# A change to a kernel

A Trainium2 kernel in Tile. Each change is traced through the code before it is run; then its result is given, and at the end why.

## The inputs

From the reference program:

~~~python
D_MODEL = 1024
BATCH = 1
SEQ = 512
DEPTH = 1
HEAD_DIM = 64
NSA_HEADS = 8
NSA_KV_GROUPS = 2
NSA_GROUP = NSA_HEADS // NSA_KV_GROUPS
NSA_WIDTH = NSA_HEADS * HEAD_DIM
NSA_KV_WIDTH = NSA_KV_GROUPS * HEAD_DIM
CMP_BLOCK = 32
CMP_STRIDE = 16
CMP_SPAN = CMP_BLOCK // CMP_STRIDE
CMP_HIDDEN = 256
SLC_BLOCK = 64
SLC_RATIO = SLC_BLOCK // CMP_STRIDE
SLC_TOPK = 16
OVERLAP_W = (1, 2, 2, 2, 1)
WINDOW = 512
WIN_QBLOCK = 128
REL_BUCKETS = 32
REL_MAX_DIST = 128
RWKV_HEADS = 8
RWKV_WIDTH = RWKV_HEADS * HEAD_DIM
LORA_W = 64
LORA_A = 64
LORA_G = 128
GN_EPS = 64e-5
D_FF = 2816
CONV_WIDTH = 3
RMS_EPS = 1e-6
NEG_INF = -1e30
FORCE = 1e9
RWKV_SIZES = (RWKV_WIDTH, RWKV_WIDTH, RWKV_WIDTH, LORA_W, LORA_A, LORA_G)
RWKV_IN_WIDTH = sum(RWKV_SIZES)
RWKV_SPLITS = tuple(np.cumsum(RWKV_SIZES)[:-1].tolist())
IN_WIDTH = sum(IN_SIZES)
IN_SPLITS = tuple(np.cumsum(IN_SIZES)[:-1].tolist())
kernel_name = 'hybrid_nsa_rwkv7_convffn'
~~~

The reference program's inputs, by name, type and shape:

~~~text
x: float32 [1, 512, 1024]
attn_norm_g: float32 [1, 1024]
w_in: float32 [1, 1024, 5144]
rel_bias: float32 [32, 8]
q_norm_g: float32 [1, 64]
k_norm_g: float32 [1, 64]
cmp_pe_k: float32 [1, 32, 64]
cmp_w1_k: float32 [1, 2048, 256]
cmp_w2_k: float32 [1, 256, 64]
cmp_pe_v: float32 [1, 32, 64]
cmp_w1_v: float32 [1, 2048, 256]
cmp_w2_v: float32 [1, 256, 64]
rwkv_mu: float32 [1, 1792]
rwkv_w0: float32 [1, 512]
rwkv_w2: float32 [1, 64, 512]
rwkv_a0: float32 [1, 512]
rwkv_a2: float32 [1, 64, 512]
rwkv_g2: float32 [1, 128, 512]
rwkv_k_k: float32 [1, 512]
rwkv_k_a: float32 [1, 512]
rwkv_r_k: float32 [1, 8, 64]
rwkv_ln_g: float32 [1, 512]
rwkv_ln_b: float32 [1, 512]
w_proj_a: float32 [1, 512, 1024]
w_proj_b: float32 [1, 512, 1024]
w_out: float32 [1, 1024, 1024]
ffn_norm_g: float32 [1, 1024]
w_up: float32 [1, 1024, 5632]
conv_w: float32 [1, 3, 5632]
conv_b: float32 [1, 5632]
w_down: float32 [1, 2816, 1024]
~~~

## The kernel

This version passes the check below. Parts that the changes do not touch are left out, as marked.

~~~python
import math
from contextlib import ExitStack
import numpy as np
import concourse.bass as bass
import concourse.tile as tile
from concourse import mybir
from concourse._compat import with_exitstack
F32 = mybir.dt.float32
F32R = mybir.dt.float32r
AF = mybir.ActivationFunctionType
ALU = mybir.AluOpType
AX = mybir.AxisListType
PSUM = bass.MemoryType.PSUM
DRAM = bass.MemoryType.DRAM
S = 512
D = 1024
NT = S // 128
KT = D // 128
DH = 64
H = 8
NH2 = H // 2
C = 64
NCH = S // C
DFF = 2816
NF = DFF // 128
NCMP = 31
NEG = -1e30
NGB = 2
DECAY = math.exp(-0.5)
O_Q, O_KC, O_VC, O_KS, O_VS, O_KW, O_VW, O_GATE, O_RWKV, O_GA, O_GB = (
    0, 512, 640, 768, 896, 1024, 1152, 1280, 1304, 3096, 4120)
W_SW = O_RWKV - O_KS
ROWS = {}
# ... lines 34 to 39 left out
NROWS = _n
NR0 = ROWS["ffn_norm_g"][0]
DBG = {}
def consts_array():
    p = np.arange(128)
    q = np.arange(128)
    ident = np.eye(128)
    s, t = p[:, None] % C, q[None, :] % C
    mask = np.where(q[None, :] < C, s < t, s <= t)
    ones = (p[:, None] // DH) == (q[None, :] // DH)
    cmask = p[:, None] >= np.arange(32)[None, :] * 16 + 31
    return np.concatenate([ident, mask, ones, cmask], axis=1).astype(np.float32)
def onehot_array():
    def bucket(n):
        m = np.maximum(n, 1).astype(np.float32)
        ratio = np.log(m / np.float32(16)) / np.float32(math.log(8.0))
        large = np.minimum(16 + (ratio * np.float32(16)).astype(np.int32), 31)
        return np.where(n < 16, n, large)
    out = []
    for dist in (255 - np.arange(384), np.arange(384) - 127):
        oh = np.zeros((33, dist.size), np.float32)
        ok = dist >= 0
        oh[bucket(np.maximum(dist, 0)), np.arange(dist.size)] = ok
        oh[32] = ~ok
# ... lines 64 to 66 left out
def hybrid_block(ctx: ExitStack, tc: tile.TileContext, A: dict, out: bass.AP):
    nc = tc.nc
    v, sc, te = nc.vector, nc.scalar, nc.tensor
    def dbg(name, ap):
        if name in DBG:
            nc.sync.dma_start(DBG[name], ap)
    x_in = A["x"][0]
    w_in = A["w_in"][0]
    cp = ctx.enter_context(tc.tile_pool(name="const", bufs=1))
    ps = ctx.enter_context(tc.tile_pool(name="psum", bufs=1, space=PSUM))
    hp = ctx.enter_context(tc.tile_pool(name="hT", bufs=1))
    dp = ctx.enter_context(tc.tile_pool(name="dram", bufs=1, space=DRAM))
    wp = ctx.enter_context(tc.tile_pool(name="w", bufs=1))
    def pool(name, side="left"):
        cm = tc.tile_pool(name=name, bufs=1, side=side)
        return cm, cm.__enter__()
    def close(cm):
        cm.__exit__(None, None, None)
    def bank(tag, bufs, shape=(128, 512)):
        return ps.tile(list(shape), F32, name="ps_" + tag, tag=tag, bufs=bufs)
    def mmb():
        return bank("mm", 4)
    def pa():
        return bank("a", 2)
    def pb():
        return bank("b", 2)
    def mm(o, l, r, start, stop):
        te.matmul(o, lhsT=l, rhs=r, start=start, stop=stop)
    def act(o, i, f=AF.Copy, **kw):
        sc.activation(o, i, f, **kw)
    def tt(o, a, b, op):
        v.tensor_tensor(o, a, b, op=op)
    def ts(o, a, s1, s2, op0=ALU.mult, op1=ALU.add):
        if s2 is None:
            v.tensor_scalar(o, a, s1, None, op0=op0)
        else:
            v.tensor_scalar(o, a, s1, s2, op0=op0, op1=op1)
    def stt(o, a, s, b, op0=ALU.mult, op1=ALU.add):
        v.scalar_tensor_tensor(o, a, s, b, op0=op0, op1=op1)
    kc = cp.tile([128, 416], F32, name="kc")
    ident, mask, ones, cmask = kc[:, 0:128], kc[:, 128:256], kc[:, 256:384], kc[:, 384:416]
    prm = cp.tile([128, NROWS], F32, name="prm")
    cw = cp.tile([128, 4, 2 * NF], F32, name="cw")
    xp_cm, xp = pool("x")
    xt = xp.tile([128, NT, D], F32, name="xt")
    one = xp.tile([128, 1], F32, name="one")
    v.memset(one, 1.0)
    act(one, one, AF.Sqrt)
    pr0 = xp.tile([8, 128], F32, name="pr0")
# ... lines 116 to 119 left out
    pra = xp.tile([NR0, 128], F32, name="pra")
# ... lines 121 to 126 left out
    ang = cp.tile([128, 8], F32, name="ang")
    pt = pa()
    te.transpose(pt[:, 0:8], pr0, ident[0:8, 0:8])
    v.tensor_copy(ang, pt[:, 0:8])
    def col(name, i=0):
        r0, n = ROWS[name]
        return prm[:, r0 + i:r0 + i + 1]
    def cols(name):
        r0, n = ROWS[name]
        return prm[:, r0:r0 + n]
    def rstd(ap, n, eps=1e-6, tag=""):
        p, w = ap.shape
        m, y = (cp.tile([128, 32], F32, name=k, tag=k + tag, bufs=2)[0:p, 0:w] for k in ("rs_m", "rs_y"))
        ts(m, ap, 1.0 / n, eps)
        act(ap, m, AF.Sqrt)
        v.reciprocal(ap, ap)
        tt(y, ap, ap, ALU.mult)
        tt(y, y, m, ALU.mult)
        ts(y, y, -0.5, 1.5)
        tt(ap, ap, y, ALU.mult)
    def square_sums(ss, h, xt, t, hf):
        cs = slice(512 * hf, 512 * hf + 512)
        act(h[:, cs], xt[:, t, cs], AF.Square, accum_out=ss[:, t, hf:hf + 1])
    def norm_transpose(xt, gcols, hh, hl, ss, hs):
        for t in range(NT):
            r = ss[:, t, 0:1]
            tt(r, r, ss[:, t, 1:2], ALU.add)
            rstd(r, D)
            ts(hs[t], xt[:, t], r, None)
        for k in range(KT):
            pt = mmb() if k < 4 else pa() if k < 6 else pb()
            for t in range(NT):
                te.transpose(pt[:, 128 * t:128 * t + 128], hs[t][:, 128 * k:128 * k + 128], ident)
            act(hh[:, k], pt, AF.Copy, scale=gcols[:, k:k + 1])
            stt(hl[:, k], pt, gcols[:, k:k + 1], hh[:, k].bitcast(F32), ALU.mult, ALU.subtract)
    def norm_tiles(pool_):
        return (cp.tile([128, NT, 2], F32, name="ss", tag="ss"),
                [pool_.tile([128, D], F32, name="h", tag="h", bufs=NT) for _ in range(NT)])
    hh = hp.tile([128, KT, S], F32R, name="hh", tag="hh")
    hl = hp.tile([128, KT, S], F32R, name="hl", tag="hl")
    ss, hs = norm_tiles(xp)
    for t in range(NT):
        for hf in range(2):
            square_sums(ss, hs[t], xt, t, hf)
    norm_transpose(xt, ang, hh, hl, ss, hs)
    pt = mmb()
    te.transpose(pt[:, 0:NR0], pra, ident[0:NR0, 0:NR0])
    v.tensor_copy(prm[:, 0:NR0], pt[:, 0:NR0])
    omm = cp.tile([128, 14], F32, name="omm")
    ts(omm, cols("rwkv_mu"), -1.0, 1.0)
    w0h = cp.tile([128, 4], F32, name="w0h")
    ts(w0h, cols("rwkv_w0"), 0.5, None)
    a0h = cp.tile([128, 4], F32, name="a0h")
    ts(a0h, cols("rwkv_a0"), 0.5, None)
    oma = cp.tile([128, 4], F32, name="oma")
    ts(oma, cols("rwkv_k_a"), -1.0, 1.0)
    dbg("hh", hh.bitcast(F32))
    dbg("hl", hl.bitcast(F32))
    close(xp_cm)
    def weight_tiles():
        def cols(w, o, kt=KT, eng=v):
            return w[:, o:o + 128], kt, 128, eng
        def rows(w, o, n, kt=KT, eng=v):
            step = 1024 // n
            for k0 in range(0, kt, step):
                kn = min(step, kt - k0)
                yield w[128 * k0:128 * (k0 + kn), o:o + n], kn, n, eng
        pool_ = nc.gpsimd
        yield cols(w_in, O_RWKV + 1536, eng=pool_)
        yield cols(w_in, O_RWKV + 1664, eng=pool_)
        for p in range(NH2):
            for o in (512, 0, 1024):
                yield cols(w_in, O_RWKV + o + 128 * p)
        for a in range(2):
            yield cols(w_in, O_KC + 128 * a, eng=pool_)
        yield from rows(w_in, O_Q, 512, eng=pool_)
        yield from rows(w_in, O_KS, 256, eng=pool_)
        yield from rows(w_in, O_KW, 280, eng=pool_)
        for m in range(KT):
            yield cols(w_in, O_GA + 128 * m, eng=pool_)
        for m in range(NGB):
            yield cols(w_in, O_GB + 128 * m, eng=pool_)
        for m in range(KT):
            if m + NGB < KT:
                yield cols(w_in, O_GB + 128 * (m + NGB), eng=pool_)
            yield cols(A["w_proj_b"][0], 128 * m, NH2, eng=pool_)
        for m in range(KT):
            yield cols(A["w_proj_a"][0], 128 * m, NH2)
        for hf in range(2):
            yield from rows(A["w_out"][0], 512 * hf, 512)
        for f in range(NF):
            yield cols(A["w_up"][0], DFF + 128 * f)
            yield cols(A["w_up"][0], 128 * f)
        for hf in range(2):
            yield from rows(A["w_down"][0], 512 * hf, 512, NF)
    wtiles = weight_tiles()
    ahead = []
    def wload():
        nxt = next(wtiles, None)
        if nxt is not None:
            src, kt, n, eng = nxt
            raw = wp.tile([128, kt, n], F32, name="raw", tag="raw", bufs=3)
            nc.sync.dma_start(raw, src.rearrange("(k p) n -> p k n", p=128))
            hi = wp.tile([128, kt, n], F32R, name="whi", tag="whi", bufs=2)
            act(hi, raw)
            lo = wp.tile([128, kt, n], F32R, name="wlo", tag="wlo", bufs=2)
            eng.tensor_tensor(lo, raw, hi.bitcast(F32), op=ALU.subtract)
            ahead.append((hi, lo))
    def wnext(kt, n):
        wload()
        hi, lo = ahead.pop(0)
        assert hi.shape == (128, kt, n) or list(hi.shape) == [128, kt, n]
        return hi, lo
    wload()
    def run(g):
        while True:
            try:
                next(g)
            except StopIteration as e:
                return e.value
    def dense_fm_g(xh, xl, kt=KT):
        hi, lo = wnext(kt, 128)
        p = mmb()
        for k in range(kt):
            mm(p, hi[:, k], xh[:, k], k == 0, False)
            mm(p, hi[:, k], xl[:, k], False, False)
            if 4 * k == 3 * kt - 4:
                yield
        for k in range(kt):
            mm(p, lo[:, k], xh[:, k], False, k == kt - 1)
        return p
    def dense_fm(xh, xl, kt=KT):
        return run(dense_fm_g(xh, xl, kt))
    gp_cm, gp = pool("tb", "right")
    rp_cm, rp = pool("rwkv", "right")
    mp_cm, mp = pool("mixl")
    tp_cm, tp = pool("rtmp")
    AR = mp.tile([128, NH2, NCH, 2, C], F32, name="AR", tag="AR")
    AB = rp.tile([128, NCH, NH2, 2, 128], F32, name="AB")
    BKT = rp.tile([128, NCH, NH2, 2, DH], F32, name="BKT")
    UV = rp.tile([128, NCH, NH2, 2, DH], F32, name="UV")
    BO = gp.tile([128, 4, S], F32, name="BO", tag="BO")
    PC = rp.tile([128, NH2, NCH], F32, name="PC")
    sg = gp.tile([128, S], F32, name="sg", tag="sg")
    g2 = gp.tile([128, 512], F32, name="g2", tag="g2")
    scanm = tp.tile([128, NCH, C], F32, name="scanm")
    v.memset(scanm, 1.0)
    v.memset(scanm[:, :, 0:1], 0.0)
    wa = tp.tile([128, 512], F32, name="wa")
    nc.gpsimd.dma_start(wa[0:64], A["rwkv_w2"][0])
    nc.gpsimd.dma_start(wa[64:128], A["rwkv_a2"][0])
    nc.gpsimd.dma_start(g2, A["rwkv_g2"][0])
    def shift_mix(p, m, dst):
        mu = col("rwkv_mu", m)
        act(dst, p, AF.Copy, scale=omm[:, m:m + 1])
        stt(dst[:, 1:], p[:, :-1], mu, dst[:, 1:])
    def t2(name, bufs=1):
        return tp.tile([128, S], F32, name=name, tag=name, bufs=bufs)
    xw = t2("xw")
    shift_mix(dense_fm(hh, hl), 12, xw)
    act(xw[0:64], xw[0:64], AF.Tanh)
    shift_mix(dense_fm(hh, hl), 13, sg)
    act(sg, sg, AF.Tanh, scale=0.5)
    ts(sg, sg, 0.5, 0.5)
    prb = tp.tile([NROWS - NR0, 128], F32, name="prb")
    for name, (r0, n) in ROWS.items():
        if r0 >= NR0:
            r0 -= NR0
            src = A[name]
            if name.startswith("cmp_pe"):
                src = src.rearrange("l a d -> l (a d)")
            if n == 1:
                nc.gpsimd.dma_start(prb[r0:r0 + 1, 0:64], src)
                nc.gpsimd.dma_start(prb[r0:r0 + 1, 64:128], src)
            else:
                nc.gpsimd.dma_start(prb[r0:r0 + n], src[0].rearrange("(r p) -> r p", p=128))
    cr = tp.tile([88, 2, 128], F32, name="cr")
    nc.gpsimd.dma_start(cr[0:44, 0], A["conv_w"][0, 0].rearrange("(r p) -> r p", p=128))
    nc.gpsimd.dma_start(cr[44:88, 0], A["conv_w"][0, 1].rearrange("(r p) -> r p", p=128))
    nc.gpsimd.dma_start(cr[0:44, 1], A["conv_w"][0, 2].rearrange("(r p) -> r p", p=128))
    nc.gpsimd.dma_start(cr[44:88, 1], A["conv_b"][0].rearrange("(r p) -> r p", p=128))
    def chunks(ap):
        return ap.rearrange("p (c t) -> p c t", t=C)
    for p in range(NH2):
        cs = slice(128 * p, 128 * p + 128)
        if p == 1:
            rbx = tp.tile([33, 8], F32, name="rbx")
            v.memset(rbx[32:33], NEG)
            oh = tp.tile([33, 384], F32, name="oh")
            sc.dma_start(rbx[0:32], A["rel_bias"])
            sc.dma_start(oh, A["onehot"][:, 0:384])
            vb = tp.tile([8, 384], F32, name="vb")
            pt = pa()
            mm(pt[0:8, 0:384], rbx, oh[:, 0:384], True, True)
            v.tensor_copy(vb, pt[0:8, 0:384])
            vd = dp.tile([8, 128 * 385], F32, name="vd")
            sc.dma_start(vd.rearrange("h (i m) -> h i m", m=385)[:, :, 0:384], vb[:, None, :].to_broadcast([8, 128, 384]))
            pt = pa()
            te.transpose(pt[:, 0:NROWS - NR0], prb, ident[0:NROWS - NR0, 0:NROWS - NR0])
            v.tensor_copy(prm[:, NR0:NROWS], pt[:, 0:NROWS - NR0])
            qg8 = cp.tile([128, 1], F32, name="qg8")
            ts(qg8, col("q_norm_g"), 0.125, None)
            pt = pa()
            te.transpose(pt[:, 0:88], cr[:, 0], ident[0:88, 0:88])
            te.transpose(pt[:, 88:176], cr[:, 1], ident[0:88, 0:88])
            v.tensor_copy(cw.rearrange("p a f -> p (a f)"), pt[:, 0:176])
        zw = pa()
        mm(zw, wa[0:64, cs], xw[0:64], True, True)
        cl = t2("cl")
        act(cl, zw, AF.Tanh, scale=0.5, bias=w0h[:, p:p + 1])
        ts(cl, cl, -0.5 * DECAY, -0.5 * DECAY)
        cum = t2("cum")
        v.tensor_tensor_scan(out=cum, data0=scanm.rearrange("p c t -> p (c t)"), data1=cl, initial=0.0,
                             op0=ALU.mult, op1=ALU.add)
        ep = tp.tile([128, NCH, C + 1], F32, name="ep", tag="ep")
        v.memset(ep[:, :, 0:1], 1.0)
        act(ep[:, :, 1:], chunks(cum), AF.Exp)
        pi = t2("pi")
        act(pi, cum, AF.Exp, scale=-1.0)
        v.tensor_copy(PC[:, p, :, None], ep[:, :, C:C + 1])
        za = pa()
        mm(za, wa[64:128, cs], xw[64:128], True, True)
        aa = t2("aa")
        act(aa, za, AF.Tanh, scale=0.5, bias=a0h[:, p:p + 1])
        ts(aa, aa, 0.5, 0.5)
        kx = t2("kx")
        shift_mix(dense_fm(hh, hl), 4 + p, kx)
        rx = t2("rx")
        shift_mix(dense_fm(hh, hl), p, rx)
        vx = t2("vx")
        shift_mix(dense_fm(hh, hl), 8 + p, vx)
        kk = t2("kk")
        act(kk, kx, AF.Square, scale=col("rwkv_k_k", p))
        ss = pa()
        mm(ss, ones, kk, True, True)
        rn = t2("rn")
        ts(rn, ss, 1e-24, None, op0=ALU.max)
        act(rn, rn, AF.Ln)
        act(rn, rn, AF.Exp, scale=-0.5)
        stt(kk, kx, col("rwkv_k_k", p), rn, ALU.mult, ALU.mult)
        stt(AR[:, p, :, 0, :], chunks(kk), -1.0, ep[:, :, 0:C], ALU.mult, ALU.mult)
        tt(AR[:, p, :, 1, :], chunks(rx), ep[:, :, 1:], ALU.mult)
        bh = tp.tile([128, NCH, 3, C], F32, name="bh", tag="bh")
        tt(kk, kk, aa, ALU.mult)
        tt(bh[:, :, 0, :], chunks(kk), chunks(pi), ALU.mult)
        v.tensor_copy(bh[64:128, :, 2, :], bh[64:128, :, 0, :])
        ts(aa, aa, col("rwkv_k_a", p), oma[:, p:p + 1])
        tt(kx, kx, aa, ALU.mult)
        tt(bh[:, :, 1, :], chunks(kx), chunks(pi), ALU.mult)
        tv = t2("tv")
        stt(tv, rx, col("rwkv_r_k", p), kx, ALU.mult, ALU.mult)
        bs = pa()
        mm(bs, ones, tv, True, True)
        tt(BO[:, p], bs, vx, ALU.mult)
        pt = pb()
        for i in range(4):
            te.transpose(pt[:, 128 * i:128 * i + 128], vx[:, 128 * i:128 * i + 128], ident)
        for r in range(2):
            for cc in range(2):
                act(UV[64 - 64 * r:128 - 64 * r, cc::2, p, r, :],
                    pt[64 * cc:64 * cc + 64].rearrange("p (c r d) -> p c r d", r=2, d=DH)[:, :, r, :])
        ptr = [pb(), pa()]
        for c in range(NCH):
            for r in range(2):
                rs = slice(64 * r, 64 * r + 64)
                te.transpose(ptr[r][:, 64 * c:64 * c + 64], bh[rs, c, r:r + 2].rearrange("p a t -> p (a t)"),
                             ident[rs, rs])
        for r in range(2):
            act(BKT[:, :, p, r, :], ptr[r].rearrange("p (c j) -> p c j", c=NCH))
        for c0 in range(0, NCH, 4):
            ptr = [pb(), pa()]
            for i in range(4):
                for r in range(2):
                    rs = slice(64 * r, 64 * r + 64)
                    mm(ptr[r][:, 128 * i:128 * i + 128], bh[rs, c0 + i, r:r + 2].rearrange("p a t -> p (a t)"),
                       AR[rs, p, c0 + i].rearrange("p a t -> p (a t)"), True, True)
            for r in range(2):
                tt(AB[:, c0:c0 + 4, p, r, :], ptr[r].rearrange("p (c t) -> p c t", c=4),
                   mask[:, None, :].to_broadcast([128, 4, 128]), ALU.mult)
    dbg("AR", AR)
    dbg("BO", BO)
    close(tp_cm)
    m2_cm, m2 = pool("mix2")
    cm_cm, cm = pool("cmp")
    tp_cm, tp = pool("rinv")
    ABq = [AB.rearrange("p c a r t -> p (c a) r t")[:, :, g, :] for g in range(2)]
    inv = tp.tile([128, 2, 32, 32], F32, name="inv", tag="inv")
    Nn, Tn = inv[:, 0], inv[:, 1]
    v.memset(Tn, 0.0)
    v.memset(Tn.rearrange("p t s -> p (t s)")[:, 0:1024:33], 1.0)
    for g in range(2):
        for b in range(2):
            r = 64 * g + 32 * b
            v.transpose(Nn[r:r + 32].rearrange("p t s -> p t s"),
                        ABq[g][r:r + 32, :, 32 * b:32 * b + 32].rearrange("p q t -> p t q"))
    for k in range(31):
        m, n = 31 - k, k + 1
        tm = tp.tile([128, 256], F32, name="Tm", tag="Tm")
        tmv = tm[:, 0:m * n].rearrange("p (t s) -> p t s", s=n)
        tt(tmv, Nn[:, k + 1:, k:k + 1].to_broadcast([128, m, n]),
           Tn[:, k:k + 1, 0:n].to_broadcast([128, m, n]), ALU.mult)
        tt(Tn[:, k + 1:, 0:n], Tn[:, k + 1:, 0:n], tmv, ALU.add)
    Y1 = tp.tile([128, 32, 32], F32, name="Y1", tag="Y1")
    for g in range(2):
        for b in range(2):
            r = 64 * g + 32 * b
            v.transpose(ABq[g][r:r + 32, :, 32 * b:32 * b + 32].rearrange("p q t -> p t q"), Tn[r:r + 32])
        v.transpose(Y1[64 * g:64 * g + 32].rearrange("p q s -> p s q"),
                    Tn[64 * g:64 * g + 32].rearrange("p t s -> p s t"))
    for q0 in range(0, 32, 16):
        qq = slice(q0, q0 + 16)
        ptr = [pa(), pb()]
        for i in range(16):
            for g in range(2):
                lo, hi = slice(64 * g, 64 * g + 32), slice(64 * g + 32, 64 * g + 64)
                mm(ptr[g][hi, 32 * i:32 * i + 32], ABq[g][lo, q0 + i, 32:64], Y1[lo, q0 + i], True, True)
        for g in range(2):
            hi = slice(64 * g + 32, 64 * g + 64)
            act(Y1[hi, qq].rearrange("p q s -> p (q s)"), ptr[g][hi])
        ptr = [pa(), pb()]
        for i in range(16):
            for g in range(2):
                lo, hi = slice(64 * g, 64 * g + 32), slice(64 * g + 32, 64 * g + 64)
                mm(ptr[g][lo, 32 * i:32 * i + 32], Y1[hi, q0 + i], ABq[g][hi, q0 + i, 32:64], True, True)
        for g in range(2):
            lo = slice(64 * g, 64 * g + 32)
            act(ABq[g][lo, qq, 32:64], ptr[g][lo].rearrange("p (q t) -> p q t", t=32))
    dbg("AB", AB)
    def dense_tok_g(n, xh, xl, kt=KT, between=None):
        banks = [mmb() for _ in range(NT)]
        step = 1024 // n
        tiles = [list(range(k0, min(k0 + step, kt))) for k0 in range(0, kt, step)]
        def passes(parts, ts_):
            for part in range(2):
                for ks, w in parts:
                    for i, k in enumerate(ks):
                        for t in ts_:
                            qs = slice(128 * t, 128 * t + 128)
                            if part == 0:
                                mm(banks[t][:, 0:n], xh[:, k, qs], w[0][:, i], k == 0, False)
                                mm(banks[t][:, 0:n], xl[:, k, qs], w[0][:, i], False, False)
                            else:
                                mm(banks[t][:, 0:n], xh[:, k, qs], w[1][:, i], False, k == kt - 1)
        for ks in tiles[:-2]:
            passes([(ks, wnext(len(ks), n))], range(NT))
            if between:
                w1step()
        last = [(ks, wnext(len(ks), n)) for ks in tiles[-2:]]
        for t in range(NT):
            passes(last, [t])
            if between:
                w1step()
            if t < NT - 1:
                yield
        return banks
    def dense_tok(*a, **kw):
        return run(dense_tok_g(*a, **kw))
    QK = m2.tile([128, 4096], F32, name="QK", tag="QK")
    qn = QK[:, 0:2048].rearrange("p (t c) -> p t c", t=NT)
    kn = QK[:, 2048:3072].rearrange("p (t b c) -> p t b c", t=NT, b=2)
    Dc = QK[:, 3072:4096].rearrange("p (a g t) -> p a g t", a=2, g=2)
    vt = m2.tile([128, NT, 2, 128], F32, name="vt")
    gts = m2.tile([128, NT, 24], F32, name="gts")
    qss = m2.tile([128, NT, 8], F32, name="qss")
    kss = m2.tile([128, 2, NT, 2], F32, name="kss")
    def sumsq(dst, src, raw, tmp):
        act(tmp, src, AF.Square)
        act(raw, src)
        v.tensor_reduce(dst, heads(tmp), axis=AX.X, op=ALU.add)
    def heads(ap):
        return ap.rearrange("p (h d) -> p h d", d=DH)
# ... lines 498 to 506 left out
    cw2 = cm.tile([128, 2, 2, DH], F32, name="cw2")
    for a, s_ in enumerate("kv"):
        sc.dma_start(cw2[:, a], A["cmp_w2_" + s_][0].rearrange("(m p) d -> p m d", p=128))
    hid_ps = pb()
    w1steps = []
    for a, s_ in enumerate("kv"):
        R = cm.tile([128, 16, 2, 32], F32, name="R", tag="R")
        v.memset(R[:, :, :, 31:32], 0.0)
        r0 = ROWS["cmp_pe_" + s_][0]
        for g in range(2):
            dv = Dc[:, a, g].rearrange("p (n j) -> p j n", j=8)
            for jh in range(2):
                tt(R[:, 8 * jh:8 * jh + 8, g, 0:31], dv[:, :, jh:31 + jh],
                   prm[:, r0 + 8 * jh:r0 + 8 * jh + 8, None].to_broadcast([128, 8, 31]), ALU.add)
        for m in range(2):
            for jh in range(2):
                w1steps.append((a, s_, R, m, jh))
    def w1step():
        a, s_, R, m, jh = w1steps.pop(0)
        w1 = cm.tile([128, 8, 128], F32, name="w1", tag="w1", bufs=2)
        nc.sync.dma_start(w1, A["cmp_w1_" + s_][0][1024 * jh:1024 * jh + 1024, 128 * m:128 * m + 128]
                          .rearrange("(k p) n -> p k n", p=128))
        for j in range(8):
            c0 = 64 * (2 * a + m)
            mm(hid_ps[:, c0:c0 + 64], w1[:, j], R[:, 8 * jh + j].rearrange("p g n -> p (g n)"),
               jh + j == 0, jh * 8 + j == 15)
    bq = dense_tok(512, hh, hl, between=w1steps)
    oh = QK[0:33, 2560:2944]
    rbx = QK[0:33, 2944:2952]
    nc.gpsimd.memset(rbx[32:33], NEG)
    sc.dma_start(rbx[0:32], A["rel_bias"])
    sc.dma_start(oh, A["onehot"][:, 384:768])
    BC = cp.tile([128, H, 56], F32, name="BC")
    pt = pb()
    for k in range(17):
        mm(pt[:, 8 * k:8 * k + 8], oh[:, 256 - 16 * k:384 - 16 * k], rbx, True, True)
    v.tensor_copy(BC[:, :, 14:31], pt[:, 0:136].rearrange("p (k h) -> p h k", h=8))
    v.tensor_copy(BC[:, :, 0:14], BC[:, :, 14:15].to_broadcast([128, H, 14]))
    nc.gpsimd.memset(BC[:, :, 31:56], NEG)
    for t in range(NT):
        sumsq(qss[:, t], bq[t], qn[:, t], QK[:, 2048:2560])
    rstd(qss.rearrange("p t h -> p (t h)"), DH)
    for t in range(NT):
        nc.gpsimd.tensor_tensor(heads(qn[:, t]), heads(qn[:, t]), qss[:, t, :, None].to_broadcast([128, 8, DH]),
                                op=ALU.mult)
    def kv_proj(b, n):
        bkv = yield from dense_tok_g(n, hh, hl)
        for t in range(NT):
            sumsq(kss[:, b, t], bkv[t][:, 0:128], kn[:, t, b], bkv[t][:, 384:512])
            act(vt[:, t, b], bkv[t][:, 128:256])
            if b == 1:
                act(gts[:, t], bkv[t][:, 256:280], AF.Tanh, scale=0.5)
        rstd(kss[:, b].rearrange("p t h -> p (t h)"), DH)
        for t in range(NT):
            nc.gpsimd.tensor_tensor(heads(kn[:, t, b]), heads(kn[:, t, b]),
                                    kss[:, b, t, :, None].to_broadcast([128, 2, DH]), op=ALU.mult)
    run(kv_proj(0, 256))
    while w1steps:
        w1step()
    hid = cm.tile([128, 4, 64], F32, name="hid")
    hidf = hid.rearrange("p a n -> p (a n)")
    hx = hid_ps[:, 0:256]
    act(hidf, hx, AF.Square)
    ts(hidf, hidf, 0.044715, 1.0)
    tt(hidf, hidf, hx, ALU.mult)
    act(hidf, hidf, AF.Tanh, scale=math.sqrt(2.0 / math.pi))
    stt(hidf, hidf, 1.0, hx, ALU.add, ALU.mult)
    kc_ps = pa()
    for a in range(2):
        for g in range(2):
# ... lines 577 to 579 left out
    vc = m2.tile([32, 2, DH], F32, name="vc")
    act(vc.rearrange("p g d -> p (g d)"), kc_ps[0:32, 128:256], AF.Copy, scale=0.5)
    kcd = cm.tile([32, 2, 2, DH], F32, name="kcd")
    kcs = cm.tile([32, 2], F32, name="kcs")
    for g in range(2):
        act(kcd[:, g, 0], kc_ps[0:32, 64 * g:64 * g + 64], AF.Copy, scale=0.5)
        act(kcd[:, g, 1], kcd[:, g, 0], AF.Square, accum_out=kcs[:, g:g + 1])
    rstd(kcs, DH)
    for g in range(2):
        ts(kcd[:, g, 1], kcd[:, g, 0], kcs[:, g:g + 1], None)
        ts(kcd[:, g, 0], kcd[:, g, 0], kcs[:, g:g + 1], None)
    pt = pa()
    kg = col("k_norm_g")
    for g in range(2):
        te.transpose(pt[:, 32 * g:32 * g + 32], kcd[:, g].rearrange("p a d -> p (a d)"), ident[0:32, 0:32])
    KCh = m2.tile([128, 2, 32], F32R, name="KCh")
    KCl = m2.tile([128, 2, 32], F32R, name="KCl")
    ptv = pt[:, 0:64].rearrange("p (g n) -> p g n", g=2)
    act(KCh, ptv, AF.Copy, scale=kg)
# ... lines 599 to 602 left out
    sg2 = sgp.tile([128, KT, S], F32, name="siga")
    siga = [sg2[:, m] for m in range(KT)]
    tp_cm, tp = pool("rseq")
    def group_norm(c0, Ys):
        n1 = tp.tile([128, H], F32, name="n1", tag="n1", bufs=2)
        n2 = tp.tile([128, H], F32, name="n2", tag="n2", bufs=2)
# ... lines 609 to 612 left out
        sq = tp.tile([128, H, DH], F32, name="sq", tag="o", bufs=2)
# ... lines 614 to 617 left out
        yield
        qs = slice(C * c0, C * c0 + 128)
        pt = pa()
        gg = pb()
        o = tp.tile([128, NH2, 128], F32, name="o", tag="o", bufs=2)
        for p in range(NH2):
            ps_ = slice(128 * p, 128 * p + 128)
            te.transpose(pt[:, ps_], Ys[:, 2 * p:2 * p + 2].rearrange("p h d -> p (h d)"), ident)
            mm(gg[:, ps_], g2[:, ps_], sg[:, qs], True, True)
            act(o[:, p], pt[:, ps_], AF.Identity, scale=col("rwkv_ln_g", p), bias=col("rwkv_ln_b", p))
        tt(o, o, BO[:, :, qs], ALU.add)
        tt(BO[:, :, qs], o, gg.rearrange("p (a t) -> p a t", a=NH2), ALU.mult)
    def fill_chain():
        yield from kv_proj(1, 280)
        ts(gts, gts, 0.5, 0.5)
        yield
        for m in range(KT):
            act(siga[m], (yield from dense_fm_g(hh, hl)))
            yield
    fill = fill_chain()
    def hsl(r, n=64):
        return slice(64 * r, 64 * r + n)
    def x_own(c, X):
        for p in range(NH2):
            for r in range(2):
                o = hsl(1 - r)
                mm(X[hsl(r), 64 * p:64 * p + 64], AB[o, c, p, r, 0:64], UV[o, c, p, r, :], p == 0,
                   c == 0 and p == NH2 - 1)
    with tc.manual_schedule(engines={mybir.EngineType.PE}):
        M0 = Ys = gn = None
        X = pb()
        x_own(0, X)
        next(fill, None)
        for c in range(NCH):
            Y = pa()
            if M0 is not None:
                for p in range(NH2):
                    for r in range(2):
                        mm(X[hsl(r), 64 * p:64 * p + 64], AR[hsl(r), p, c, 0, :], M0[hsl(r), p, :], False,
                           p == NH2 - 1)
                for p in range(NH2):
                    for r in range(2):
                        mm(Y[hsl(r), 64 * p:64 * p + 64], AR[hsl(r), p, c, 1, :], M0[hsl(r), p, :], p == 0, False)
            Xs = tp.tile([128, NH2, DH], F32, name="Xs", tag="Xs", bufs=2)
            v.tensor_copy(Xs, X[:, 0:256].rearrange("p (a d) -> p a d", d=DH))
            next(fill, None)
            U = pb()
            for p in range(NH2):
                for r in range(2):
                    mm(U[hsl(r), 64 * p:64 * p + 64], AB[hsl(r), c, p, r, 0:64], Xs[hsl(r), p], True, True)
            act(UV[0:64, c, :, 0, :], U[0:64, 0:256].rearrange("p (a d) -> p a d", d=DH))
            v.tensor_copy(UV[64:128, c, :, 1, :], U[64:128, 0:256].rearrange("p (a d) -> p a d", d=DH))
            if c < NCH - 1:
                X = pb()
# ... lines 672 to 676 left out
            if c < NCH - 1:
                Mp = pa()
                for p in range(NH2):
                    for r in range(2):
                        mm(Mp[hsl(r), 64 * p:64 * p + 64], BKT[:, c, p, r, :], UV[:, c, p, r, :], True, True)
                M1 = tp.tile([128, NH2, DH], F32, name="M", tag="M", bufs=2)
# ... lines 683 to 693 left out
            if c % 2 == 0:
                Ys = tp.tile([128, H, DH], F32, name="Ys", tag="Ys", bufs=2)
# ... lines 696 to 705 left out
        tb0 = tbp.tile([128, 3, S], F32, name="tb0")
# ... lines 707 to 710 left out
    obT = mp.tile([128, 2, NH2, S], F32R, name="obT", tag="AR")
# ... lines 712 to 715 left out
    tb4 = gp.tile([128, 4, S], F32, name="tb4", tag="BO")
    tb7 = gp.tile([128, 512], F32, name="tb7", tag="g2")
    sC2 = gp.tile([128, 512], F32, name="sC2", tag="sg").rearrange("p (a h n) -> p a h n", a=2, n=32)
    tb += [tb4[:, m] for m in range(4)] + [tb7]
    at_cm, at = pool("att")
    BT = at.tile([128, H, S], F32, name="BT")
    sc.dma_start(BT[:, :, 256:512], vd[:, 0:128 * 384].rearrange("h (i m) -> i h m", m=384)[:, :, 127:383])
    qst = at.tile([128, H, S], F32R, name="qst")
    for p in range(NH2):
        pt = pa()
# ... lines 726 to 731 left out
    KH = at.tile([128, 2, 2, S], F32R, name="KH")
    KL = at.tile([128, 2, 2, S], F32R, name="KL")
    for b in range(2):
        pt = pa()
# ... lines 736 to 745 left out
    def sigmoid(dst, p):
        act(dst, p, AF.Tanh, scale=0.5)
        ts(dst, dst, 0.5, 0.5)
    def fillers():
        for m in range(KT):
            sigmoid(siga[m], siga[m])
            if m + NGB < KT:
                act(tb[m + NGB], dense_fm(hh, hl))
                yield
            sigmoid(tb[m], tb[m])
            tt(tb[m], tb[m], dense_fm(obT[:, 0], obT[:, 1], 4), ALU.mult)
            yield
    fill = fillers()
    def filler(n):
        for _ in range(n):
            next(fill, None)
    oaT = m2.tile([128, 2, NH2, S], F32R, name="oaT", tag="QK")
    ev = [0]
    sCs, Ps, Os = {}, {}, {}
    def evac(pt, n):
        PT = at.tile([128, S], F32, name="PT", tag="PT", bufs=3)
        if ev[0] % 2 == 0:
            act(PT[0:n], pt[0:n])
        else:
            v.tensor_copy(PT[0:n], pt[0:n])
        ev[0] += 1
        return PT[0:n]
    def compressed(qt):
# ... lines 774 to 779 left out
        mx = at.tile([128, H], F32, name="mx", tag="mx", bufs=2)
# ... lines 781 to 792 left out
    def scores(qt, g, b):
        qs = slice(128 * qt, 128 * qt + 128)
        N = 128 * (qt + 1)
        P = at.tile([128, 4, S], F32, name="P", tag="P", bufs=2)
        nm = at.tile([128, 4], F32, name="nm", tag="nm", bufs=2)
        sm = at.tile([128, 4], F32, name="sm", tag="sm", bufs=2)
# ... lines 799 to 814 left out
    def values(qt, g, b):
        qs = slice(128 * qt, 128 * qt + 128)
        def pv(lhsT, PT, first, last):
            for r in range(2):
                mm(O[64 * r:64 * r + 64, 0:256].rearrange("p (a q) -> p a q", a=2), lhsT,
                   PT.rearrange("p (h q) -> p h q", h=4)[:, r::2, :], first, last)
        if b == 0:
            O = Os[qt, g] = mmb()
# ... lines 823 to 826 left out
        O = Os[qt, g]
        P = Ps.pop((qt, g, b))
# ... lines 829 to 854 left out
    mT = me.tile([128, 2, KT, S], F32R, name="mT")
    for m in range(KT):
        cs = slice(128 * m, 128 * m + 128)
        pA = dense_fm(oaT[:, 0], oaT[:, 1], 4)
        ta = me.tile([128, S], F32, name="ta", tag="ta", bufs=2)
# ... lines 860 to 867 left out
    x1 = xr.tile([128, NT, D], F32, name="x1")
# ... lines 869 to 872 left out
        cs = slice(512 * hf, 512 * hf + 512)
# ... lines 874 to 880 left out
    hh = hp.tile([128, KT, S], F32R, name="hh", tag="hh")
    hl = hp.tile([128, KT, S], F32R, name="hl", tag="hl")
# ... lines 883 to 889 left out
    aT = fp.tile([128, 2, NF, S], F32R, name="aT")
    def conv(p, f, name):
        c = fp.tile([128, S], F32, name=name, tag=name, bufs=2)
        act(c, p, AF.Identity, scale=cw[:, 2, f:f + 1], bias=cw[:, 3, f:f + 1])
        stt(c[:, 1:], p[:, :-1], cw[:, 1, f:f + 1], c[:, 1:])
        stt(c[:, 2:], p[:, :-2], cw[:, 0, f:f + 1], c[:, 2:])
        return c
# ... lines 897 to 905 left out
        cs = slice(512 * hf, 512 * hf + 512)
# ... lines 907 to 912 left out
_INS = ['x', 'attn_norm_g', 'w_in', 'rel_bias', 'q_norm_g', 'k_norm_g', 'cmp_pe_k', 'cmp_w1_k', 'cmp_w2_k',
# ... lines 914 to 916 left out
def kernel(**inputs):
# ... lines 918 to 924 left out
    for n, a in given.items():
        arrays[f"in_{n}_dram"] = a
        aps[n] = nc.dram_tensor(f"in_{n}_dram", a.shape, mybir.dt.from_np(a.dtype), kind="ExternalInput").ap()
    o = nc.dram_tensor("out_0_dram", (1, S, D), F32, kind="ExternalOutput").ap()
# ... lines 929 to 933 left out
~~~

## The check

Each version is built for the chip and then run in the instruction-level simulator with its race detector on. The run must end, and the outputs must be finite and agree with the reference within bounds. A version can fail by a data race, a semaphore race, a deadlock, NaN or inf, wrong values, a read of memory that it has not written, or a refusal by the build. The simulator fills memory that was never written with NaN and refuses most reads of bytes that still belong to an earlier tile. Tile gives a tile its slot at its first write; tiles of one tag take their slots in the order in which the code first writes them, while other ready work may be reordered; a deadlock over slots is found when the kernel is built.

## Change 1, to the kernel above

~~~diff
--- before.py
+++ after.py
@@ -176,10 +176,12 @@
     ts(omm, cols("rwkv_mu"), -1.0, 1.0)
     w0h = cp.tile([128, 4], F32, name="w0h")
     ts(w0h, cols("rwkv_w0"), 0.5, None)
+    kah = cp.tile([128, 4], F32, name="kah")
+    ts(kah, cols("rwkv_k_a"), 0.5, None)
     a0h = cp.tile([128, 4], F32, name="a0h")
     ts(a0h, cols("rwkv_a0"), 0.5, None)
     oma = cp.tile([128, 4], F32, name="oma")
-    ts(oma, cols("rwkv_k_a"), -1.0, 1.0)
+    ts(oma, cols("rwkv_k_a"), -0.5, 1.0)
     dbg("hh", hh.bitcast(F32))
     dbg("hl", hl.bitcast(F32))
     close(xp_cm)
@@ -220,13 +222,17 @@
         for hf in range(2):
             yield from rows(A["w_down"][0], 512 * hf, 512, NF)
     wtiles = weight_tiles()
-    ahead = []
+    loads, ahead = [], []
     def wload():
         nxt = next(wtiles, None)
         if nxt is not None:
             src, kt, n, eng = nxt
             raw = wp.tile([128, kt, n], F32, name="raw", tag="raw", bufs=3)
             nc.sync.dma_start(raw, src.rearrange("(k p) n -> p k n", p=128))
+            loads.append((raw, kt, n, eng))
+    def wsplit():
+        if loads:
+            raw, kt, n, eng = loads.pop(0)
             hi = wp.tile([128, kt, n], F32R, name="whi", tag="whi", bufs=2)
             act(hi, raw)
             lo = wp.tile([128, kt, n], F32R, name="wlo", tag="wlo", bufs=2)
@@ -234,10 +240,13 @@
             ahead.append((hi, lo))
     def wnext(kt, n):
         wload()
+        wsplit()
         hi, lo = ahead.pop(0)
         assert hi.shape == (128, kt, n) or list(hi.shape) == [128, kt, n]
         return hi, lo
     wload()
+    wload()
+    wsplit()
     def run(g):
         while True:
             try:
@@ -307,54 +316,42 @@
     nc.gpsimd.dma_start(cr[44:88, 1], A["conv_b"][0].rearrange("(r p) -> r p", p=128))
     def chunks(ap):
         return ap.rearrange("p (c t) -> p c t", t=C)
-    for p in range(NH2):
+    def late_params():
+        pt = pa()
+        te.transpose(pt[:, 0:NROWS - NR0], prb, ident[0:NROWS - NR0, 0:NROWS - NR0])
+        v.tensor_copy(prm[:, NR0:NROWS], pt[:, 0:NROWS - NR0])
+        ts(qg8, col("q_norm_g"), 0.125, None)
+        pt = pa()
+        te.transpose(pt[:, 0:88], cr[:, 0], ident[0:88, 0:88])
+        te.transpose(pt[:, 88:176], cr[:, 1], ident[0:88, 0:88])
+        v.tensor_copy(cw.rearrange("p a f -> p (a f)"), pt[:, 0:176])
+    qg8 = cp.tile([128, 1], F32, name="qg8")
+    L = {}
+    def front(p):
         cs = slice(128 * p, 128 * p + 128)
-        if p == 1:
-            rbx = tp.tile([33, 8], F32, name="rbx")
-            v.memset(rbx[32:33], NEG)
-            oh = tp.tile([33, 384], F32, name="oh")
-            sc.dma_start(rbx[0:32], A["rel_bias"])
-            sc.dma_start(oh, A["onehot"][:, 0:384])
-            vb = tp.tile([8, 384], F32, name="vb")
-            pt = pa()
-            mm(pt[0:8, 0:384], rbx, oh[:, 0:384], True, True)
-            v.tensor_copy(vb, pt[0:8, 0:384])
-            vd = dp.tile([8, 128 * 385], F32, name="vd")
-            sc.dma_start(vd.rearrange("h (i m) -> h i m", m=385)[:, :, 0:384], vb[:, None, :].to_broadcast([8, 128, 384]))
-            pt = pa()
-            te.transpose(pt[:, 0:NROWS - NR0], prb, ident[0:NROWS - NR0, 0:NROWS - NR0])
-            v.tensor_copy(prm[:, NR0:NROWS], pt[:, 0:NROWS - NR0])
-            qg8 = cp.tile([128, 1], F32, name="qg8")
-            ts(qg8, col("q_norm_g"), 0.125, None)
-            pt = pa()
-            te.transpose(pt[:, 0:88], cr[:, 0], ident[0:88, 0:88])
-            te.transpose(pt[:, 88:176], cr[:, 1], ident[0:88, 0:88])
-            v.tensor_copy(cw.rearrange("p a f -> p (a f)"), pt[:, 0:176])
-        zw = pa()
+        kx = t2("kx", 2)
+        pk = dense_fm(hh, hl)
+        zw, za = pa(), pb()
         mm(zw, wa[0:64, cs], xw[0:64], True, True)
+        mm(za, wa[64:128, cs], xw[64:128], True, True)
+        shift_mix(pk, 4 + p, kx)
         cl = t2("cl")
         act(cl, zw, AF.Tanh, scale=0.5, bias=w0h[:, p:p + 1])
+        aa = t2("aa", 2)
+        act(aa, za, AF.Tanh, scale=0.5, bias=a0h[:, p:p + 1])
         ts(cl, cl, -0.5 * DECAY, -0.5 * DECAY)
         cum = t2("cum")
         v.tensor_tensor_scan(out=cum, data0=scanm.rearrange("p c t -> p (c t)"), data1=cl, initial=0.0,
                              op0=ALU.mult, op1=ALU.add)
-        ep = tp.tile([128, NCH, C + 1], F32, name="ep", tag="ep")
+        ep = tp.tile([128, NCH, C + 1], F32, name="ep", tag="ep", bufs=2)
         v.memset(ep[:, :, 0:1], 1.0)
         act(ep[:, :, 1:], chunks(cum), AF.Exp)
-        pi = t2("pi")
+        pi = t2("pi", 2)
         act(pi, cum, AF.Exp, scale=-1.0)
         v.tensor_copy(PC[:, p, :, None], ep[:, :, C:C + 1])
-        za = pa()
-        mm(za, wa[64:128, cs], xw[64:128], True, True)
-        aa = t2("aa")
-        act(aa, za, AF.Tanh, scale=0.5, bias=a0h[:, p:p + 1])
-        ts(aa, aa, 0.5, 0.5)
-        kx = t2("kx")
-        shift_mix(dense_fm(hh, hl), 4 + p, kx)
-        rx = t2("rx")
-        shift_mix(dense_fm(hh, hl), p, rx)
-        vx = t2("vx")
-        shift_mix(dense_fm(hh, hl), 8 + p, vx)
+        L[p] = dict(kx=kx, aa=aa, ep=ep, pi=pi)
+    def norms(p):
+        kx = L[p]["kx"]
         kk = t2("kk")
         act(kk, kx, AF.Square, scale=col("rwkv_k_k", p))
         ss = pa()
@@ -363,21 +360,14 @@
         ts(rn, ss, 1e-24, None, op0=ALU.max)
         act(rn, rn, AF.Ln)
         act(rn, rn, AF.Exp, scale=-0.5)
-        stt(kk, kx, col("rwkv_k_k", p), rn, ALU.mult, ALU.mult)
-        stt(AR[:, p, :, 0, :], chunks(kk), -1.0, ep[:, :, 0:C], ALU.mult, ALU.mult)
-        tt(AR[:, p, :, 1, :], chunks(rx), ep[:, :, 1:], ALU.mult)
-        bh = tp.tile([128, NCH, 3, C], F32, name="bh", tag="bh")
-        tt(kk, kk, aa, ALU.mult)
-        tt(bh[:, :, 0, :], chunks(kk), chunks(pi), ALU.mult)
-        v.tensor_copy(bh[64:128, :, 2, :], bh[64:128, :, 0, :])
-        ts(aa, aa, col("rwkv_k_a", p), oma[:, p:p + 1])
-        tt(kx, kx, aa, ALU.mult)
-        tt(bh[:, :, 1, :], chunks(kx), chunks(pi), ALU.mult)
-        tv = t2("tv")
-        stt(tv, rx, col("rwkv_r_k", p), kx, ALU.mult, ALU.mult)
-        bs = pa()
-        mm(bs, ones, tv, True, True)
-        tt(BO[:, p], bs, vx, ALU.mult)
+        L[p].update(kk=kk, rn=rn)
+    def receptance(p):
+        rx = t2("rx", 2)
+        shift_mix(dense_fm(hh, hl), p, rx)
+        L[p]["rx"] = rx
+    def values_of(p):
+        vx = t2("vx")
+        shift_mix(dense_fm(hh, hl), 8 + p, vx)
         pt = pb()
         for i in range(4):
             te.transpose(pt[:, 128 * i:128 * i + 128], vx[:, 128 * i:128 * i + 128], ident)
@@ -385,6 +375,27 @@
             for cc in range(2):
                 act(UV[64 - 64 * r:128 - 64 * r, cc::2, p, r, :],
                     pt[64 * cc:64 * cc + 64].rearrange("p (c r d) -> p c r d", r=2, d=DH)[:, :, r, :])
+        L[p]["vx"] = vx
+    def vectors(p):
+        kx, aa, ep, pi, kk, rn, rx, vx = (L[p][k] for k in ("kx", "aa", "ep", "pi", "kk", "rn", "rx", "vx"))
+        stt(kk, kx, col("rwkv_k_k", p), rn, ALU.mult, ALU.mult)
+        stt(AR[:, p, :, 0, :], chunks(kk), -1.0, ep[:, :, 0:C], ALU.mult, ALU.mult)
+        stt(kk, aa, 1.0, kk, ALU.add, ALU.mult)
+        bh = tp.tile([128, NCH, 3, C], F32, name="bh", tag="bh")
+        stt(bh[:, :, 0, :], chunks(kk), 0.5, chunks(pi), ALU.mult, ALU.mult)
+        v.tensor_copy(bh[64:128, :, 2, :], bh[64:128, :, 0, :])
+        ts(aa, aa, kah[:, p:p + 1], oma[:, p:p + 1])
+        tt(kx, kx, aa, ALU.mult)
+        tt(bh[:, :, 1, :], chunks(kx), chunks(pi), ALU.mult)
+        tt(AR[:, p, :, 1, :], chunks(rx), ep[:, :, 1:], ALU.mult)
+        tv = t2("tv")
+        stt(tv, rx, col("rwkv_r_k", p), kx, ALU.mult, ALU.mult)
+        L[p]["bh"] = bh
+        bs = pa()
+        mm(bs, ones, tv, True, True)
+        tt(BO[:, p], bs, vx, ALU.mult)
+    def gram(p):
+        bh = L[p]["bh"]
         ptr = [pb(), pa()]
         for c in range(NCH):
             for r in range(2):
@@ -403,6 +414,21 @@
             for r in range(2):
                 tt(AB[:, c0:c0 + 4, p, r, :], ptr[r].rearrange("p (c t) -> p c t", c=4),
                    mask[:, None, :].to_broadcast([128, 4, 128]), ALU.mult)
+    front(0)
+    norms(0)
+    receptance(0)
+    values_of(0)
+    late_params()
+    for p in range(NH2):
+        if p + 1 < NH2:
+            front(p + 1)
+        vectors(p)
+        if p + 1 < NH2:
+            receptance(p + 1)
+            norms(p + 1)
+        gram(p)
+        if p + 1 < NH2:
+            values_of(p + 1)
     dbg("AR", AR)
     dbg("BO", BO)
     close(tp_cm)
@@ -426,32 +452,6 @@
         tt(tmv, Nn[:, k + 1:, k:k + 1].to_broadcast([128, m, n]),
            Tn[:, k:k + 1, 0:n].to_broadcast([128, m, n]), ALU.mult)
         tt(Tn[:, k + 1:, 0:n], Tn[:, k + 1:, 0:n], tmv, ALU.add)
-    Y1 = tp.tile([128, 32, 32], F32, name="Y1", tag="Y1")
-    for g in range(2):
-        for b in range(2):
-            r = 64 * g + 32 * b
-            v.transpose(ABq[g][r:r + 32, :, 32 * b:32 * b + 32].rearrange("p q t -> p t q"), Tn[r:r + 32])
-        v.transpose(Y1[64 * g:64 * g + 32].rearrange("p q s -> p s q"),
-                    Tn[64 * g:64 * g + 32].rearrange("p t s -> p s t"))
-    for q0 in range(0, 32, 16):
-        qq = slice(q0, q0 + 16)
-        ptr = [pa(), pb()]
-        for i in range(16):
-            for g in range(2):
-                lo, hi = slice(64 * g, 64 * g + 32), slice(64 * g + 32, 64 * g + 64)
-                mm(ptr[g][hi, 32 * i:32 * i + 32], ABq[g][lo, q0 + i, 32:64], Y1[lo, q0 + i], True, True)
-        for g in range(2):
-            hi = slice(64 * g + 32, 64 * g + 64)
-            act(Y1[hi, qq].rearrange("p q s -> p (q s)"), ptr[g][hi])
-        ptr = [pa(), pb()]
-        for i in range(16):
-            for g in range(2):
-                lo, hi = slice(64 * g, 64 * g + 32), slice(64 * g + 32, 64 * g + 64)
-                mm(ptr[g][lo, 32 * i:32 * i + 32], Y1[hi, q0 + i], ABq[g][hi, q0 + i, 32:64], True, True)
-        for g in range(2):
-            lo = slice(64 * g, 64 * g + 32)
-            act(ABq[g][lo, qq, 32:64], ptr[g][lo].rearrange("p (q t) -> p q t", t=32))
-    dbg("AB", AB)
     def dense_tok_g(n, xh, xl, kt=KT, between=None):
         banks = [mmb() for _ in range(NT)]
         step = 1024 // n
@@ -531,6 +531,8 @@
             mm(hid_ps[:, c0:c0 + 64], w1[:, j], R[:, 8 * jh + j].rearrange("p g n -> p (g n)"),
                jh + j == 0, jh * 8 + j == 15)
     bq = dense_tok(512, hh, hl, between=w1steps)
+    while w1steps:
+        w1step()
     oh = QK[0:33, 2560:2944]
     rbx = QK[0:33, 2944:2952]
     nc.gpsimd.memset(rbx[32:33], NEG)
@@ -560,9 +562,34 @@
         for t in range(NT):
             nc.gpsimd.tensor_tensor(heads(kn[:, t, b]), heads(kn[:, t, b]),
                                     kss[:, b, t, :, None].to_broadcast([128, 2, DH]), op=ALU.mult)
+    Y1 = tp.tile([128, 32, 32], F32, name="Y1", tag="Y1")
+    for g in range(2):
+        v.transpose(Y1[64 * g:64 * g + 32].rearrange("p q s -> p s q"),
+                    Tn[64 * g:64 * g + 32].rearrange("p t s -> p s t"))
+    for b in (1, 0):
+        for g in range(2):
+            r = 64 * g + 32 * b
+            v.transpose(ABq[g][r:r + 32, :, 32 * b:32 * b + 32].rearrange("p q t -> p t q"), Tn[r:r + 32])
+    for q0 in range(0, 32, 16):
+        qq = slice(q0, q0 + 16)
+        ptr = [pa(), pb()]
+        for i in range(16):
+            for g in range(2):
+                lo, hi = slice(64 * g, 64 * g + 32), slice(64 * g + 32, 64 * g + 64)
+                mm(ptr[g][hi, 32 * i:32 * i + 32], ABq[g][lo, q0 + i, 32:64], Y1[lo, q0 + i], True, True)
+        for g in range(2):
+            hi = slice(64 * g + 32, 64 * g + 64)
+            act(Y1[hi, qq].rearrange("p q s -> p (q s)"), ptr[g][hi])
+        ptr = [pa(), pb()]
+        for i in range(16):
+            for g in range(2):
+                lo, hi = slice(64 * g, 64 * g + 32), slice(64 * g + 32, 64 * g + 64)
+                mm(ptr[g][lo, 32 * i:32 * i + 32], Y1[hi, q0 + i], ABq[g][hi, q0 + i, 32:64], True, True)
+        for g in range(2):
+            lo = slice(64 * g, 64 * g + 32)
+            act(ABq[g][lo, qq, 32:64], ptr[g][lo].rearrange("p (q t) -> p q t", t=32))
+    dbg("AB", AB)
     run(kv_proj(0, 256))
-    while w1steps:
-        w1step()
     hid = cm.tile([128, 4, 64], F32, name="hid")
     hidf = hid.rearrange("p a n -> p (a n)")
     hx = hid_ps[:, 0:256]
@@ -645,6 +672,15 @@
                    c == 0 and p == NH2 - 1)
     with tc.manual_schedule(engines={mybir.EngineType.PE}):
         M0 = Ys = gn = None
+        rbx, oh, vb = QK[0:33, 3464:3472], QK[0:33, 3072:3456], QK[0:8, 3480:3864]
+        nc.gpsimd.memset(rbx[32:33], NEG)
+        sc.dma_start(rbx[0:32], A["rel_bias"])
+        sc.dma_start(oh, A["onehot"][:, 0:384])
+        pt = pa()
+        mm(pt[0:8, 0:384], rbx, oh[:, 0:384], True, True)
+        v.tensor_copy(vb, pt[0:8, 0:384])
+        vd = dp.tile([8, 128 * 385], F32, name="vd")
+        sc.dma_start(vd.rearrange("h (i m) -> h i m", m=385)[:, :, 0:384], vb[:, None, :].to_broadcast([8, 128, 384]))
         X = pb()
         x_own(0, X)
         next(fill, None)
~~~

### Trace

1. The diff, in order.
 - Parameters: new `kah` [128,4] in `cp`; `oma` now uses -0.5.
 - Weights: `wload` only fills `raw` (3 slots); new `wsplit` writes `whi`/`wlo` (2 slots each); two loads and one split as prologue.
 - The `p` loop becomes `front`, `norms`, `receptance`, `values_of`, `vectors`, `gram`, `late_params`. `kx`, `aa`, `pi`, `rx`, `ep` get 2 slots; `za` moves from `pa` to `pb`. The tanh of `aa` is no longer turned into a sigmoid.
 - The `Y1` block moves behind `dense_tok(512,...)`, with the transposes reordered; the `w1step` drain moves ahead of it.
 - `rbx`, `oh`, `vb` become views of `QK` columns 3072..3863, filled inside the manual PE block, where `vd` is now made.

2. Algebra of the new `aa`. With T = tanh, a = 0.5T + 0.5. The old factor was `k_a*a + 1 - k_a` = 0.5 k_a T + 1 - 0.5 k_a. The new line `ts(aa, aa, kah, oma)` gives exactly this. `stt(kk, aa, 1.0, kk, ALU.add, ALU.mult)` gives (T+1)kk, and the 0.5 comes in the `bh[:, :, 0, :]` line. `AR[:, p, :, 0]` reads `kk` before that line alters it. Values are preserved. `kah` reads `rwkv_k_a`, the same early `prm` rows that `oma` reads, after the copy into `prm[:, 0:NR0]`.

3. Are the weights consumed in generator order? The generator yields, per p, offsets 512, 0, 1024: k, r, v. Calls: `front(0)` k, `receptance(0)` r, `values_of(0)` v, then `front(1)`, `receptance(1)`, `values_of(1)`, and so on to p=3. `norms`, `vectors` and `gram` call no `wnext`. The order matches.

4. Weight slots. Prologue: raw 0 and 1 loaded, tile 0 split. First `wnext`: raw 2 loaded, tile 1 split, tile 0 popped. Call i: raw i+2 loaded, i+1 split, i popped. Raw i+2 takes the slot of raw i-1, split two calls earlier. At the end `next` gives None while `loads` still holds the last tile; the call for the last but one splits it, and the last call pops it with nothing left to split. No pop from an empty list.
 Can `dense_tok_g` lock, which takes its last two tiles b-1 and b before their matmuls? `wnext` for b writes hi of b+1 into the slot of b-1, so that write waits for matmuls on b-1. Those need only hi/lo of b-1 and b, already split. The split of b+1 feeds none of them, and raw b+2 needs only the split of b-1. No cycle.

5. Slots of the new pipeline, p=0. `front(0)` writes kx0, cl, aa0, cum, ep0, pi0; `norms(0)` kk0, rn0; then rx0, vx0. In the loop `front(1)` takes second slots of kx, aa, ep, pi; cl and cum have been read by then. `vectors(0)` reads all of p=0 and writes bh0. `receptance(1)` takes rx slot 2; `norms(1)` needs kk and rn, whose last readers are in `vectors(0)`, earlier in code. `gram(0)` reads bh0; `values_of(1)` needs vx, last read by `tt(BO[:, p], bs, vx, ...)` in `vectors(0)`. In the middle trip p=1, `front(2)` reuses kx0's slot, last read in `vectors(0)`; `vectors(1)` writes bh after `gram(0)`. At p=3 the guards skip p=4. Every reuse follows its last reader in code.

6. PSUM in this part: `zw` on a, `za` on b, each read by one activation. The two matmuls sit side by side on rows 0-63 and 64-127, which are different row tiles; the Trainium skill warns against two row tiles writing one bank × quadrant together. Their tiles carry different tags and therefore different banks. `gram` likewise gives r=0 and r=1 separate banks. Closed.

7. Reads before writes: `late_params` needs `prb` and `cr`, DMA'd before, and `qg8`, defined before the call. `norms(0)` and `vectors(0)` use `rwkv_k_k` and `rwkv_r_k`; whether these rows lie below NR0 is in a left-out line, but `late_params()` runs before `vectors(0)`, and the old p=0 pass read `rwkv_k_k` before the late copy, so that row must be written early for the old version to give right values. `bh[0:64, :, 2]` is unwritten, but r=0 reads `r:r+2` = slots 0 and 1 on partitions 0-63. Fine.

8. Space while `rtmp` is open, bytes per partition. hh+hl 32768; w pool 12288+8192+8192 = 28672; BO, sg, g2 12288; AB, BKT, UV, PC 65664; AR 16384. Sum 155776. `rtmp`: nine single 2048 tiles (scanm, wa, xw, cl, cum, kk, rn, vx, tv) 18432; kx, aa, pi, rx 16384; ep 4160; bh 6144; prb at most 512; cr 1024: 46656. Together 202432. `const`: kc 1664, cw 704, BC 1792, rs tiles 1024, the small ones about 290, prm some 400: about 5.8 KB. Total near 208,300 against about 208 KiB, some 212,800. About 4.5 KB remains; left-out lines could add a few small `cp` tiles, not obviously that much. It fits, narrowly.

9. The moved `Y1` block. `Tn` and `inv` stay untouched in `rinv`; where `rinv` closes is in left-out lines. Lines 599 to 602 precede the next `tp_cm, tp = pool("rseq")`, a natural place; the printed lines show no earlier closing. Order: Y1 lower rows read `Tn` only; transposes b=1 then b=0 write the diagonal blocks of AB, which `Nn` consumed earlier. The first matmul reads `ABq[lo, 32:64]`, the second reads `Y1[hi]` and the b=1 block; the last activation overwrites `ABq[lo, 32:64]` after that read. Nothing between the old and new place reads AB, and `x_own` comes later.

10. Does `hid_ps`, one of two b banks, choke the block, which asks for four `pb()` in turn? Each ptr b is evacuated by an `act` before the next is needed, so the one free b bank serves all four. Were the held slot demanded, its readers (`act(hidf, hx, ...)` and the following ones) depend only on the w1 matmuls, now all ahead. `w1steps`: 2·2·2 = 8; `dense_tok(512)` has 4 tiles, 2 steps in its first loop plus 4 in the t loop, leaving 2 for the drain. The order of accumulation groups is unchanged, each finished before the next start.

11. The `QK` views. `oh` 3072..3455, `rbx` 3464..3471, `vb` 3480..3863 are disjoint and all within `Dc` (3072..4095). `Dc` is read by the R additions only, whose w1 matmuls are done; Tile orders the overwrite. kn ends at 3071, so the key data survives. rbx rows 0..31 by DMA, row 32 by memset, oh 33 rows by DMA: all K=33 inputs written. `vb` is written on 8 partitions, 384 columns, then read by the vd DMA. `oaT` with tag QK takes the slot after these accessors. GpSimd memset is on SBUF, legal.

12. Manual PE order: the bias matmul waits for two DMAs and a memset, none of which needs a later PE instruction; `pt` (a) is freed by one copy, then `Y = pa()` proceeds. `vd` is written before BT's DMA in code, with the same name in the same function scope. Closed.

13. Weighing: no fault was found. Riskiest is the b-bank use beside `hid_ps`, closed by `while w1steps: w1step()` ahead of the block and the evacuating `act` lines. Space margin and the left-out closing of `rinv` are the residue. The forecast is a pass.

Verdict before the run: it passes the check (chance of passing: 85 in 100).

### Result

The version passed the check. It also gave the right result on a Trainium2 chip.

## Why change 1 passed

A near version was refused by the build:

~~~text
ValueError: Not enough space for pool "rseq" with 15.15625 kb per partition, max_allocated=0 in MemoryType.SB. There was 12.46875 kb per partition left
  Pool allocated at kernel.py:82
  line 961, in kernel: hybrid_block(tc, aps, o)
~~~

From that version to this one (the hunks that bear on the fault; 8 others are left out):

~~~diff
--- before.py
+++ after.py
@@ -223,18 +223,23 @@
             yield from rows(A["w_down"][0], 512 * hf, 512, NF)
     wtiles = weight_tiles()
-    ahead = []
+    loads, ahead = [], []
     def wload():
         nxt = next(wtiles, None)
         if nxt is not None:
             src, kt, n, eng = nxt
-            lo = wp.tile([128, kt, n], F32R, name="wlo", tag="wlo", bufs=4)
-            raw = lo.bitcast(F32)
+            raw = wp.tile([128, kt, n], F32, name="raw", tag="raw", bufs=3)
             nc.sync.dma_start(raw, src.rearrange("(k p) n -> p k n", p=128))
-            hi = wp.tile([128, kt, n], F32R, name="whi", tag="whi", bufs=3)
+            loads.append((raw, kt, n, eng))
+    def wsplit():
+        if loads:
+            raw, kt, n, eng = loads.pop(0)
+            hi = wp.tile([128, kt, n], F32R, name="whi", tag="whi", bufs=2)
             act(hi, raw)
+            lo = wp.tile([128, kt, n], F32R, name="wlo", tag="wlo", bufs=2)
             eng.tensor_tensor(lo, raw, hi.bitcast(F32), op=ALU.subtract)
             ahead.append((hi, lo))
     def wnext(kt, n):
         wload()
+        wsplit()
         hi, lo = ahead.pop(0)
         assert hi.shape == (128, kt, n) or list(hi.shape) == [128, kt, n]
@@ -666,10 +673,8 @@
     with tc.manual_schedule(engines={mybir.EngineType.PE}):
         M0 = Ys = gn = None
-        rbx = tp.tile([33, 8], F32, name="rbx")
-        v.memset(rbx[32:33], NEG)
-        oh = tp.tile([33, 384], F32, name="oh")
+        rbx, oh, vb = QK[0:33, 3464:3472], QK[0:33, 3072:3456], QK[0:8, 3480:3864]
+        nc.gpsimd.memset(rbx[32:33], NEG)
         sc.dma_start(rbx[0:32], A["rel_bias"])
         sc.dma_start(oh, A["onehot"][:, 0:384])
-        vb = tp.tile([8, 384], F32, name="vb")
         pt = pa()
         mm(pt[0:8, 0:384], rbx, oh[:, 0:384], True, True)
~~~

The tightest place the near run exposes is the SBUF space for the pool `rseq`, opened as `tp_cm, tp = pool("rseq")`. The printed tiles of that pool add up in bytes: `n1` and `n2` 128, tag `o` 4096, `Xs` 2048, `M` 2048, `Ys` 4096, together 12416.

The near version also drew three tiles from `tp`: `rbx` 32, `oh` 1536 and `vb` 1536, together 3104. The total, 15520 bytes, is exactly the message's 15.15625 kb. The message leaves 12.46875 kb, which is 12768 bytes, so that version was 2752 short.

The line `rbx, oh, vb = QK[0:33, 3464:3472], QK[0:33, 3072:3456], QK[0:8, 3480:3864]` takes no new space. `rseq` falls to 12416 bytes and has 352 to spare, if the space left is unchanged. That is likely: the `w` pool costs 28672 bytes both ways (4 + 3 slots of 4096 before, 3 + 2 + 2 now).

The views are safe because they lie in `Dc`, columns 3072 to 4095, past the end of `kn`, and the printed readers of `Dc`, the `R` additions, come earlier.

The deciding rule, that a pool must fit in the space left, comes from the message; the sizes come from the code.

The trace in hindsight. The forecast was right. Step 11 came nearest to the deciding line: it showed the `QK` views disjoint and clear of `kn`, but never said that they keep 3104 bytes out of `rseq`. Step 8 added up only the space in use while `rtmp` is open, and its sums recount (46656, 202432); the pool with 352 bytes to spare was not added up, though its printed tiles give 12416. Step 13 named the `hid_ps` bank as riskiest, and the near run does not bear on that. Step 9 rested on left-out lines for where `rinv` closes, and step 11 for other readers of `Dc`; the pass settles both for the simulator. Step 8's doubt about left-out `cp` tiles is settled by the build.

To carry over. When a change moves temporaries into a later phase, add up in bytes the pool open there as well as the one they left. If views of a dead tile replace new tiles, check that the old contents have had their last reader.
